# A change to a kernel

A Trainium2 kernel in raw Bass. Each change is traced through the code before it is run; then its result is given, and at the end why.

## The inputs

From the reference program:

~~~python
D_MODEL = 1024
BATCH = 1
SEQ = 512
DEPTH = 2
N_META = 16
HG_HEADS = 8
HG_KDIM = 128
HG_VDIM = 128
HG_WIDTH = HG_HEADS * HG_VDIM
HG_QK_WIDTH = HG_HEADS * HG_KDIM
CHUNK = 16
AT_HEADS = 8
AT_HEAD_DIM = 64
AT_WIDTH = AT_HEADS * 2 * AT_HEAD_DIM
MIX_WIDTH = HG_WIDTH + AT_WIDTH
Q_BLOCK = 128
ROPE_THETA = 10000.0
NORM_EPS = 1e-6
F_FLOOR = 1e-30
IN_COLS = (HG_QK_WIDTH, HG_QK_WIDTH, HG_QK_WIDTH, HG_WIDTH, HG_WIDTH,
           AT_WIDTH, AT_WIDTH, AT_WIDTH, AT_WIDTH)
IN_WIDTH = 9216
kernel_name = "hymba_hgrn2_diffattn_encoder"
_drawn_inputs = setup_inputs
def setup_inputs(seed: int = 0) -> dict:
    key = jax.random.key(seed)
    ks = jax.random.split(key, 10)
    f32 = jnp.float32
    return {
        "x": jax.random.normal(ks[0], (BATCH, SEQ, D_MODEL), f32),
        "meta_tokens": jax.random.normal(ks[1], (N_META, D_MODEL), f32),
        "norm_g": 1.0 + 0.02 * jax.random.normal(ks[2], (DEPTH, D_MODEL), f32),
        "w_in": jax.random.normal(ks[3], (DEPTH, D_MODEL, IN_WIDTH), f32) * D_MODEL ** -0.5,
        "hg_lb_logits": jax.random.normal(ks[4], (DEPTH, 2, HG_QK_WIDTH), f32),
        "hg_norm_g": 1.0 + 0.02 * jax.random.normal(ks[5], (DEPTH, HG_VDIM), f32),
        "diff_lambda": 0.1 * jax.random.normal(ks[6], (DEPTH, 4, AT_HEAD_DIM), f32),
        "diff_subln_g": 1.0 + 0.02 * jax.random.normal(ks[7], (DEPTH, 2 * AT_HEAD_DIM), f32),
        "w_out": jax.random.normal(ks[8], (DEPTH, MIX_WIDTH, D_MODEL), f32) * MIX_WIDTH ** -0.5,
        "final_norm_g": 1.0 + 0.02 * jax.random.normal(ks[9], (D_MODEL,), f32),
    }
def setup_inputs(seed=0):
    import zlib
    import numpy as np
    out = dict(_drawn_inputs(seed))
    spreads = {}
    factors = {'hg_norm_g': 4.737, 'diff_subln_g': 6.23, 'final_norm_g': 2.855}
    for name, (base, spread) in spreads.items():
        noise = np.random.default_rng([zlib.crc32(name.encode()), seed]).standard_normal(out[name].shape)
        drawn = base * np.exp(spread * noise) if base else spread * noise
        out[name] = jnp.asarray(drawn.astype(out[name].dtype))
    for name, factor in factors.items():
        out[name] = (out[name] * factor).astype(out[name].dtype)
    return out
~~~

## The kernel

This version passes the check below. Parts that the changes do not touch are left out, as marked.

~~~python
import math
from contextlib import ExitStack
import concourse.bass as bass
import numpy as np
from concourse import mybir
P = 128
DEPTH = 2
D_MODEL = 1024
N_META = 16
SEQ = 512
T = N_META + SEQ
HALF = T // 2
HG_HEADS = 8
AT_HEADS = 8
AT_HEAD_DIM = 64
HEADS = HG_HEADS + AT_HEADS
KT = D_MODEL // P
IN_TILES = 9216 // P
OUT_TILES = D_MODEL // P
NORM_EPS = 1e-6
# ... lines 21 to 26 stand in the diff
AT_TILES = ("aq", "ak", "av", "ag")
LAST = DEPTH - 1
SCALED = ("zf", "zb", "q", "v", "g", "av", "ag")
REAL_ONLY = ("q", "g", "aq", "ag", "outA", "outB", "outC")
STAGE_USE = {"zf": 0, "zb": 1, "g": 2, "aq": 0, "ak": 1, "ag": 2}
TOTALS_AT = {}
# ... lines 33 to 36 left out
TOTALS = _at
EARLY_TILES = 4
EARLY_K = KT - 1
def layer_units():
    units = []
    for c in range(HEADS):
        units += [(what, c, i, c - 1) for i, what in enumerate(HG_TILES if c < HG_HEADS else AT_TILES)]
# ... lines 44 to 49 left out
UNITS = layer_units()
LAYER_UNITS = len(UNITS)
FIRST_UNIT = {c: next(i for i, u in enumerate(UNITS) if u[1] == c and u[0] != "outA") for c in range(HEADS)}
# ... lines 53 to 61 left out
HG_STEPS = LEVELS + 5
# ... lines 63 to 73 left out
STACK_AFTER = {FIRST_UNIT[c] + (12 if c == HG_HEADS + 1 else 6): c - HG_HEADS for c in range(HG_HEADS, HEADS)}
def steps_of(c):
    return HG_STEPS if c < HG_HEADS else AT_STEPS
def mix_step(c):
    return HG_STEPS - 2 if c < HG_HEADS else 2 if c == HG_HEADS else 3
# ... lines 79 to 114 left out
def units_after(c, s):
    earlier, now = pieces_by(c, s - 2), pieces_by(c, s - 1)
    last = {i: at for at, (i, k) in enumerate(fed_pieces(c)) if k == pieces_per_unit(c) - 1}
    return [i for i, at in last.items() if earlier <= at < now]
# ... lines 119 to 128 left out
def gated_by(l, what, c):
    at = l * (3 * HG_HEADS + AT_HEADS)
    if what == "ag":
        return at + 3 * HG_HEADS + c - HG_HEADS + 1
    return at + 3 * c + STAGE_USE[what] + 1
def units_left(c):
    return units_after(c, steps_of(c)) if c >= 0 else ()
def landed():
    steps = {}
    for c in range(HEADS):
        for s in range(steps_of(c) + 1):
            for i in units_after(c, s):
                steps[i] = HG_STEPS * c + s
    return steps
LANDED = landed()
def raised():
    steps, taken = {}, set()
    for i, at in sorted(LANDED.items()):
        while at in taken:
            at += 1
        steps[i] = at
        taken.add(at)
    return steps
RAISED = raised()
def late_by(c, s, steps):
    return [i for i in LANDED if LANDED[i] + steps.get(UNITS[i][0], steps["any"]) == HG_STEPS * c + s]
def units_taken(c, s):
    return late_by(c, s, {"av": 0 if c == HG_HEADS else 1, "any": 0})
def units_gated(c, s):
    return [i for i in late_by(c, s, {"any": 1}) if UNITS[i][0] in ("zf", "zb", "g", "ag")]
def units_raised(c, s):
    return [i for i in RAISED if RAISED[i] == HG_STEPS * c + s]
def units_cut(c, s):
    return [i for i in RAISED if RAISED[i] + 1 == HG_STEPS * c + s]
def units_followed(c, s):
    wide = c == HG_HEADS
    return late_by(c, s, {"ak": 2 if wide else 1, "ag": 2 if wide else 3, "outA": 0, "outB": 0, "any": 2})
def split_turn(c, i):
# ... lines 167 to 172 stand in the diff
    f32r = mybir.dt.float32r
    i32 = mybir.dt.int32
# ... lines 175 to 182 stand in the diff
            return ctx.enter_context(nc.sbuf_tensor(name, shape, dt))
        def sem(name):
            return ctx.enter_context(nc.semaphore(name))
# ... lines 186 to 190 left out
        w_raw = sb("w_raw", [P, N_RAW, KT, P])
        w_hi = sb("w_hi", [P, N_CUT, KT, P], f32r)
        w_lo = sb("w_lo", [P, N_CUT, KT, P], f32r)
        masks = sb("masks", [P, LEVELS - 1, P], i32)
        ident = sb("ident", [P, P])
        ones = sb("ones", [P, P])
        cos_sin = sb("cos_sin", [P, 2, T])
        g_in = sb("g_in", [P, DEPTH, KT])
        g_final = sb("g_final", [P, KT])
        g_hg = sb("g_hg", [P, DEPTH])
        g_at = sb("g_at", [P, DEPTH])
        lb = sb("lb", [P, DEPTH, 2 * HG_HEADS])
        one_minus_lb = sb("one_minus_lb", [P, DEPTH, 2 * HG_HEADS])
        lb_work = sb("lb_work", [P, 4, 2 * HG_HEADS])
        lam_sum = sb("lam_sum", [P, DEPTH, 2])
        lam = sb("lam", [P, DEPTH])
# ... lines 207 to 218 left out
        q_stack = sb("q_stack", [P, 2, T], f32r)
        k_stack = sb("k_stack", [P, 2, T], f32r)
        k_low = sb("k_low", [P, 2, T], f32r)
# ... lines 222 to 228 stand in the diff
        state_b = sb("state_b", [P, N_CHUNKS, P])
        lam_in = state_f[:, :, :].rearrange("p a (b d) -> p a b d", b=2)
        lam_prod = state_b[:, 0:DEPTH, :].rearrange("p a (b d) -> p (a b) d", b=2)
        score = sb("score", [P, N_CHUNKS, P])
# ... lines 233 to 248 left out
        pair = ctx.enter_context(nc.psum_tensor("pair", [P, 2, 512], f32))
        far = ctx.enter_context(nc.psum_tensor("far", [P, 2, 512], f32))
        main, meta = far[:, 0, :], far[:, 1, :]
# ... lines 252 to 254 left out
        x_in = [sem(f"x_in{k}") for k in range(KT)]
        gain_in = sem("gain_in")
        raw_in = [sem(f"raw_in{i}") for i in range(N_RAW)]
# ... lines 258 to 263 left out
        evacuated = [sem(f"evacuated{i}") for i in range(2)]
# ... lines 265 to 271 left out
        near_done = sem("near_done")
        near_read = sem("near_read")
        k_copied = sem("k_copied")
        q_copied = sem("q_copied")
# ... lines 276 to 281 stand in the diff
        k_ready = sem("k_ready")
        kv_done = sem("kv_done")
        states_ready = sem("states_ready")
        o_done = sem("o_done")
        sq_ready = sem("sq_ready")
        o_taken = sem("o_taken")
# ... lines 288 to 335 left out
        def wait_tile(eng, n, k):
            tile = tile_order(n)[k]
            if n == 0:
                eng.wait_ge(x_in[tile], 16)
            elif tile < EARLY_TILES - 1:
                eng.wait_ge(last_added, (n - 1) * (EARLY_TILES - 1) + tile + 1)
            else:
                t = (n - 1) * LAYER_UNITS + (OUT_C if tile == EARLY_TILES - 1 else unit_of(tile))
                eng.wait_ge(evacuated[t % 2], evac_count(t))
# ... lines 345 to 347 left out
        def chunk(c):
            return slice(N_META + c * P, N_META + (c + 1) * P)
        def evac_count(t):
            return t // 2 + 1
        def result(t):
            return pair if t % LAYER_UNITS == THIRD_UNIT else proj[t % 2]
        def last_out(l, j):
            own = proj[(l * LAYER_UNITS + OUT_C) % 2]
            if l == LAST:
                return (pair, own)[j % 2][:, j // 2:j // 2 + 1, :]
            return (pair, own, far, pair)[j][:, :, :]
# ... lines 359 to 377 left out
        def normed(n):
            return slice(N_META if n == DEPTH else 0, T)
# ... lines 380 to 385 left out
        last_unit = DEPTH * LAYER_UNITS - 1
        def turned_out(j, half):
            other = 1 - last_unit % 2
            return ((pair[:, 0, :], pair[:, 1, :]), (main[:, :], proj[other][:, 1, :]),
                    (proj[other][:, 0, :], proj[1 - other][:, 0, :]), (pair[:, 0, :], pair[:, 1, :]))[j][half]
# ... lines 391 to 394 left out
        def halves_of(c, first, m, cols_at, n):
            at = ops[:, c % 2, first, cols_at:cols_at + n]
            return bass.AP(tensor=at.tensor, offset=at.offset,
                           ap=[[8 * T, P], [2 * m, n // (2 * m)], [T + m, 2], [1, m]])
        def moved_halves(c, first, m):
            at = 0 if m < N_META else N_META
            whole = halves_of(c, first, m, at, T - at)
            part, blocks, half, one = whole.ap
            return bass.AP(tensor=whole.tensor, offset=whole.offset, ap=[part, half, blocks, one])
        def own_dots():
            at = dots[:, 0, :]
            return bass.AP(tensor=at.tensor, offset=at.offset, ap=[at.ap[0], [2, T // 2], [T + 1, 2]])
        def next_dots():
            at = dots[:, 0, :]
            return bass.AP(tensor=at.tensor, offset=at.offset + 1, ap=[at.ap[0], [2, T // 2], [T - 1, 2]])
        def products_done(g, lv):
            return g * PRODUCTS + lv - 1
        def facing_totals(m, first):
            at = gate_f[:, :, 0:T] if m == 1 else totals[:, :, TOTALS_AT[m]:TOTALS]
            skip = 1 if m == N_META else 0
            n_pairs = (T if m < N_META else SEQ) // (2 * m)
            across = at.ap[1][0]
# ... lines 417 to 422 stand in the diff
            def stack_other(a):
                sp.wait_ge(stack_lo, 4 * a + 2)
                for comp, rows in enumerate(comps):
                    sp.dma_start(q_stack[comps[1 - comp], comp, :].bitcast(f32), gate_f[rows, 2, :])\
                        .then_inc(stacked, 16)
                sp.wait_ge(stack_hi, 4 * (a + 1))
# ... lines 429 to 437 stand in the diff
                if u == N_RAW:
                    for dst, src in ((ident[:, :], identity), (lb[:, :, :], lb_logits), (g_hg[:, :], hg_gain),
                                     (g_at[:, :], at_gain), (g_final[:, :], final_g),
                                     (lam_in[:, :, :, :], lambdas)):
                        sp.dma_start(dst, src).then_inc(consts_in, 16)
                if u == N_RAW + 1:
                    sp.dma_start(masks[:, :, :], level_masks).then_inc(masks_in, 16)
                    sp.dma_start(cos_sin[:, :, :], rope).then_inc(tables_in, 16)
                if u == LAYER_UNITS:
                    sp.wait_ge(stage_read, 3 * HEADS)
                    sp.dma_start(cos_sin[:, :, :], rope).then_inc(tables_in, 16)
                if u >= N_RAW:
                    sp.wait_ge(lo_cut, u - N_RAW + 1)
# ... lines 451 to 456 stand in the diff
                sp.dma_start(out_t[j], rows_out(j)).then_inc(out_stored, 16)
            sp.wait_ge(out_stored, 16 * N_CHUNKS)
        @block.gpsimd
        def _(pool):
# ... lines 461 to 466 left out
            pool.memset(cols[:, 7, :], 0.0).then_inc(pads_set, 1)
# ... lines 468 to 485 left out
            for l in range(DEPTH):
# ... lines 487 to 493 left out
        def _(act):
            own = [0]
            first_squares = [0]
            def step(ins):
                own[0] += 1
                ins.then_inc(act_step, 1)
                return own[0]
            def cut_high(u):
                act.wait_ge(raw_in[u % N_RAW], 16 * (u // N_RAW + 1))
                if u >= N_CUT:
                    act.wait_ge(unit_done, u - N_CUT + 1)
                act.activation(w_hi[:, u % N_CUT, :, :], w_raw[:, u % N_RAW, :, :], ACT.Copy)\
# ... lines 506 to 512 left out
            def cut_u_high(l, k):
                tile = tile_order(l)[k]
                if k == 0 and l > 0:
                    act.wait_ge(unit_done, (l - 1) * LAYER_UNITS + OUT_B)
# ... lines 517 to 519 left out
                act.activation(u_hi[:, tile, :], h[:, tile, :], ACT.Copy, scale=g_in[:, l, tile:tile + 1])\
# ... lines 521 to 525 left out
            def gain_out(k):
                tile = tile_order(DEPTH)[k]
                if k == 0:
                    act.wait_ge(stage_read, 3 * HEADS * DEPTH)
                wait_tile(act, DEPTH, k)
                act.activation(gained_out(tile), h[:, tile, N_META:T], ACT.Copy, scale=g_final[:, tile:tile + 1])\
                    .then_inc(gained, 1)
            def square_half(b):
                act.wait_ge(half_added, b + 1)
                if b == 0:
                    act.wait_ge(h_sq_added, DEPTH * (KT - 2) + KT - 4)
                tile = tile_order(DEPTH)[KT - 1]
                act.activation(decay[:, (KT - 1) % 4, h_half(b)], h[:, tile, h_half(b)], ACT.Square)\
                    .then_inc(half_squared, 1)
            def root_rows(j):
# ... lines 541 to 543 left out
                act.activation(rows_rms[:, j:j + 1], meta[:, j:j + 1], ACT.Sqrt,
                               bias=rows_base[:, j:j + 1]).then_inc(root_ready, 1)
            def scale_rows(j):
                act.wait_ge(rows_inv, j // 2 + 1)
                act.wait_ge(out_turned, 2 * j + 1)
                act.activation(rows_out(j)[:, 0, :], turned_out(j, 0), ACT.Copy, scale=rows_rms[:, j:j + 1])\
# ... lines 550 to 552 left out
            def raise_next(t):
                if t + N_CUT < DEPTH * LAYER_UNITS:
                    cut_high(t + N_CUT)
            def evacuate(l, i):
                what, c, j, _ = UNITS[i]
                t = l * LAYER_UNITS + i
                if what in ("aq", "ak"):
# ... lines 560 to 563 left out
                    act.activation(rows_of(l, what, stage[:, use % 2, 0, :]), grown(l, what, proj[t % 2]), ACT.Copy,
                                   scale=AT_HEAD_DIM ** -0.5 if what == "aq" else 1.0)\
                        .then_inc(evacuated[t % 2], 1)
            def gate(l, i):
                what, c, _, _ = UNITS[i]
                t = l * LAYER_UNITS + i
                use = (l * HEADS + c) * 3 + STAGE_USE[what]
                a, b = (stage[:, use % 2, x, tokens(l, what)] for x in range(2))
                if what in ("zf", "zb"):
                    d = 0 if what == "zf" else 1
                    row = d * HG_HEADS + c
                    act.wait_ge(evacuated[t % 2], evac_count(t))
# ... lines 576 to 582 left out
                    act.activation(ops[:, c % 2, (KF, KB)[d], :], b, ACT.Copy,
                                   scale=one_minus_lb[:, l, row:row + 1]).then_inc(k_scaled, 1)
                elif what in ("g", "ag"):
                    act.wait_ge(evacuated[t % 2], evac_count(t))
                    if what == "g":
                        act.activation(a, b, ACT.Sigmoid).then_inc(gated, 1)
                    else:
# ... lines 590 to 596 stand in the diff
                chunks = query_chunks(n // HEADS)
                for j in range(chunks):
                    rows = P if j < N_CHUNKS else N_META
                    ins = act.activation(o_rows[0:rows, j, :], o_rows[0:rows, j, :], ACT.Copy,
# ... lines 601 to 605 left out
            def copy_first_level(g):
# ... lines 607 to 609 left out
                act.activation(score[:, :, :], pair[:, 0, :].rearrange("p (c n) -> p c n", c=N_CHUNKS),
                               ACT.Copy).then_inc(level_read, 1)
            def raise_dots(g):
                act.wait_ge(dots_ready, 2 * (g + 1))
                act.activation(dots_hi[:, :, :], dots, ACT.Copy).then_inc(dots_raised, 1)
            def copy_keys(g, c, lv):
# ... lines 616 to 621 left out
                act.activation(dst, halves_of(c, KF, m, first, T - first), ACT.Copy).then_inc(k_copied, 1)
            def copy_queries(g, c, lv):
# ... lines 624 to 629 left out
                act.activation(dst, halves_of(c, QB, m, first, T - first), ACT.Copy).then_inc(q_copied, 1)
            def hgrn(l, c, s):
# ... lines 632 to 641 left out
                if s == TURN_KEYS:
                    copy_v(n)
                    act.wait_ge(k_turned, 2 * g + 1)
                    act.activation(cols[:, 0:4, :], pair[:, 0, :].rearrange("p (c n) -> p c n", c=4),
                                   ACT.Copy).then_inc(k_ready, 1)
                if s == TURN_KEYS + 1:
                    act.wait_ge(k_turned, 2 * g + 2)
                    step(act.activation(cols[:, 4:7, :],
                                        pair[:, 1, 0:3 * P].rearrange("p (c n) -> p c n", c=3), ACT.Copy))
                    act.activation(cols[0:N_META, 7, :], meta[0:N_META, 0:P], ACT.Copy)\
                        .then_inc(k_ready, 1)
                if s == HG_STEPS - 1:
# ... lines 654 to 657 left out
                    ins = act.activation(o_rows[:, 0:N_CHUNKS, :],
                                         main[:, :].rearrange("p (c n) -> p c n", c=4), ACT.Copy)
                    if chunks > N_CHUNKS:
                        step(ins)
                        ins = act.activation(o_rows[0:N_META, N_CHUNKS, :], meta[0:N_META, 0:P], ACT.Copy)
                    ins.then_inc(o_taken, 1)
                    act.wait_ge(o_taken, n + 1)
                    for j in range(chunks):
                        rows = P if j < N_CHUNKS else N_META
                        ins = act.activation(cols[0:rows, j, :], o_rows[0:rows, j, :], ACT.Square,
# ... lines 668 to 672 left out
            def copy_turned(a, j, chunks_before):
                rows = P if j < 4 else N_META
                act.wait_ge(p_turned, chunks_before + j + 1)
                step(act.activation(cols[:, 0:4, 0:rows],
                                    main[:, :].rearrange("p (c n) -> p c n", c=4)[:, :, 0:rows],
                                    ACT.Copy))
                act.activation(cols[0:N_META, 4, 0:rows], meta[0:N_META, 0:rows], ACT.Copy)\
                    .then_inc(pt_ready, 1)
            def attend(l, c, s):
# ... lines 682 to 696 left out
                if comp == 0 and 2 <= i < 2 + chunks:
# ... lines 698 to 704 left out
                    act.activation(o_rows[0:rows, j, :], meta[0:rows, 0:P], ACT.Copy, scale=inv)\
                        .then_inc(pv_read if j < chunks - 1 else o_taken, 1)
                    if j < chunks - 1:
                        act.wait_ge(pv_read, before(a, 4, AT_HEADS) + j + 1)
                    else:
                        act.wait_ge(o_taken, n + 1)
# ... lines 711 to 725 left out
            def round_mixed(l, c):
                n = l * HEADS + c
                if c >= HG_HEADS:
                    act.wait_ge(unit_done, l * LAYER_UNITS + OUT_A_END)
                act.wait_ge(mixed, n + 1)
                ts = tokens(l, "outA")
                act.activation(mix_hi[:, c % 8, ts], mixed_t[:, ts], ACT.Copy).then_inc(mix_hi_ready, 1)
# ... lines 733 to 805 left out
        def _(dve):
            own = [0]
            def step(ins):
                own[0] += 1
                ins.then_inc(dve_step, 1)
                return own[0]
# ... lines 812 to 843 left out
            def prepare_gains():
                dve.wait_ge(lb_exp, 2)
                for l in range(DEPTH):
# ... lines 847 to 856 left out
            def cut_low(u):
                dve.wait_ge(hi_cut, u + 1)
                dve.tensor_tensor(w_lo[:, u % N_CUT, :, :], w_raw[:, u % N_RAW, :, :],
                                  w_hi[:, u % N_CUT, :, :].bitcast(f32), ALU.subtract).then_inc(lo_cut, 1)
            def cut_after(l, units):
                for i in units:
                    if l * LAYER_UNITS + i + N_CUT < DEPTH * LAYER_UNITS:
                        cut_low(l * LAYER_UNITS + i + N_CUT)
# ... lines 865 to 874 left out
            def cut_u_low(l, k):
# ... lines 876 to 878 left out
                dve.scalar_tensor_tensor(u_lo[:, tile, :], h[:, tile, :], g_in[:, l, tile:tile + 1],
# ... lines 880 to 887 left out
            def evacuate(l, i):
# ... lines 889 to 891 left out
                t = l * LAYER_UNITS + i
# ... lines 893 to 908 left out
                else:
                    if l * HEADS + c > 0:
                        dve.wait_ge(v_turned, l * HEADS + c)
# ... lines 912 to 917 stand in the diff
                else:
                    dve.wait_ge(unit_done, last_unit + 1)
                tile = tile_order(DEPTH)[KT - 1]
                dve.tensor_tensor(h[:, tile, h_half(b)], h[:, tile, h_half(b)],
                                  proj[last_unit % 2][:, b, 0:SEQ // 2], ALU.add).then_inc(half_added, 1)
            def gain_half(b):
                tile = tile_order(DEPTH)[KT - 1]
# ... lines 925 to 927 left out
            def base_rows():
                dve.wait_ge(squares_summed, 1)
                dve.tensor_scalar(rows_base[:, :], main[:, 0:N_CHUNKS], D_MODEL * NORM_EPS, None, ALU.add)\
                    .then_inc(base_ready, 1)
            def invert_rows(b):
                dve.wait_ge(root_ready, DEPTH + 2 * (b + 1))
# ... lines 934 to 939 left out
            def follow(l, i):
                what, c, j, _ = UNITS[i]
                t = l * LAYER_UNITS + i
                n = l * HEADS + c
                if what in ("outA", "outB"):
                    dve.wait_ge(unit_done, t + 1)
                    sums = rows_of(l, what, h[:, j, :])
                    dve.tensor_tensor(sums, sums, grown(l, what, proj[t % 2]), ALU.add)\
                        .then_inc(evacuated[t % 2], 1)
# ... lines 949 to 951 left out
                if what == "outC":
                    for tile in range(EARLY_TILES):
                        first = l * LAYER_UNITS + unit_of(tile)
                        dve.wait_ge(evacuated[first % 2], evac_count(first))
# ... lines 956 to 960 left out
                        dve.tensor_tensor(sums, sums, grown(l, what, last_out(l, tile)), ALU.add)\
                            .then_inc(last_added if tile < EARLY_TILES - 1 else evacuated[t % 2], 1)
# ... lines 963 to 965 left out
                if what in ("aq", "ak"):
                    dve.wait_ge(evacuated[t % 2], evac_count(t))
# ... lines 968 to 1006 left out
            def copy_level(g, lv):
# ... lines 1008 to 1015 left out
                dve.copy_predicated(score[:, :, :], mask, src).then_inc(level_read, 1)
# ... lines 1017 to 1043 left out
            def start_operands(l, c):
# ... lines 1045 to 1052 left out
                dve.wait_ge(evacuated[t % 2], evac_count(t))
# ... lines 1054 to 1088 left out
            def chain_back(g):
# ... lines 1090 to 1093 left out
                at = TOTALS_AT[P]
# ... lines 1095 to 1099 left out
            def chain_forward(g):
                dve.wait_ge(kv_done, 2 * g + 2)
                w = step(dve.tensor_copy(state_f[:, 0, :], pair[:, 1, 0:P]))
                at = TOTALS_AT[P]
# ... lines 1104 to 1177 left out
            def row_max(a, i, comp):
                rows = P if i < 4 else N_META
                dve.wait_ge(s_done, 2 * before(a, 5, AT_HEADS) + 2 * i + comp + 1)
                dve.tensor_reduce(neg_max[0:rows, i % 2, comp:comp + 1], pair[0:rows, :, both],
# ... lines 1182 to 1209 left out
            dve.wait_ge(gain_in, 16)
            after(step(dve.tensor_scalar(g_in[:, :, :], g_in[:, :, :], math.sqrt(D_MODEL), None, ALU.mult)))
# ... lines 1212 to 1219 left out
            for u in range(2, N_CUT):
                cut_low(u)
            for l in range(DEPTH):
                invert_roots(l)
                for i in range(len(HG_TILES)):
# ... lines 1225 to 1228 left out
                        evacuate(l, 1)
                        prepare_lower_bounds()
                    if 1 <= i <= 2:
# ... lines 1232 to 1237 stand in the diff
                        for i in ahead:
                            follow(l, i)
                        if c == HG_HEADS:
                            cut_after(l, units_cut(c, s))
                        (hgrn if c < HG_HEADS else attend)(l, c, s)
                        if c == 0 and s == 1:
                            follow(l, len(HG_TILES) - 1)
# ... lines 1245 to 1247 left out
                            finish_turn(l, i)
                        for i in range(2):
                            if s == low_steps(l, c)[i] and HG_HEADS <= c + 1 < HEADS:
# ... lines 1251 to 1256 stand in the diff
                        if c != HG_HEADS:
                            cut_after(l, units_cut(c, s))
                scale_output(l * HEADS + HEADS - 1)
# ... lines 1260 to 1269 left out
                for i in range(OUT_C, LAYER_UNITS - (l == LAST)):
# ... lines 1271 to 1277 left out
            add_squares(DEPTH, KT - 2)
# ... lines 1279 to 1290 left out
        def _(pe):
            def piece(l, i, k):
                what, c, j, _ = UNITS[i]
                t = l * LAYER_UNITS + i
                if k == 0:
                    pe.wait_ge(lo_cut, t + 1)
                    if i == THIRD_UNIT:
                        if l > 0:
                            before_it = (l - 1) * LAYER_UNITS + OUT_C
                            pe.wait_ge(evacuated[before_it % 2], evac_count(before_it))
                    elif t >= 2:
                        pe.wait_ge(evacuated[t % 2], evac_count(t - 2))
# ... lines 1303 to 1312 left out
                wh, wl = w_hi[:, t % N_CUT, tile, :], w_lo[:, t % N_CUT, tile, :]
# ... lines 1314 to 1320 left out
            def last_piece(l, tile):
                t = l * LAYER_UNITS + OUT_C
                if tile == 0:
                    pe.wait_ge(lo_cut, t + 1)
                elif tile == 1:
                    pe.wait_ge(evacuated[t % 2], evac_count(t - 2))
                elif tile == EARLY_TILES - 1 and l < LAST:
                    pe.wait_ge(last_added, l * (EARLY_TILES - 1) + 1)
                wh, wl = w_hi[:, t % N_CUT, tile, :], w_lo[:, t % N_CUT, tile, :]
# ... lines 1330 to 1347 left out
            def warm_up():
                pe.wait_ge(ones_set, 1)
                for _ in range(WARM_UP):
                    pe.matmul(main[:, 0:P], ones[:, :], ones[:, :], start=True, stop=True)
            def half_piece(b, k):
                t = last_unit
                if b == k == 0:
                    pe.wait_ge(lo_cut, t + 1)
                    pe.wait_ge(evacuated[t % 2], evac_count(t - 2))
                wh, wl = w_hi[:, t % N_CUT, k, :], w_lo[:, t % N_CUT, k, :]
# ... lines 1358 to 1362 left out
            def sum_squared():
                pe.wait_ge(h_sq_added, (DEPTH + 1) * (KT - 2))
                for j in range(N_CHUNKS):
                    ins = pe.matmul(main[:, j:j + 1], sq[:, chunk(j)], ones[:, 0:1], start=True, stop=True)
                ins.then_inc(squares_summed, 1)
            def sum_last(b):
                pe.wait_ge(half_squared, b + 1)
                if b == 1:
                    pe.wait_ge(root_ready, DEPTH + 2)
                for j in range(2 * b, 2 * b + 2):
                    ins = pe.matmul(meta[:, j:j + 1], decay[:, (KT - 1) % 4, chunk(j)], ones[:, 0:1],
                                    start=True, stop=True)
                ins.then_inc(last_summed, 1)
            def turn_rows(j, halves_now=(0, 1)):
                for half in halves_now:
# ... lines 1378 to 1383 left out
                    if j == 2 and half == 0:
                        pe.wait_ge(evacuated[(last_unit - 1) % 2], evac_count(last_unit - 1))
                    if j == 3:
                        pe.wait_ge(out_by_dve if half else out_by_act, 1)
                    for tile in range(4 * half, 4 * half + 4):
                        at = (tile - 4 * half) * P
                        ins = pe.transpose(turned_out(j, half)[:, at:at + P],
                                           gained_out(tile)[:, j * P:(j + 1) * P], ident[:, :])
                    ins.then_inc(out_turned, 1)
            def turn_v(l, c):
                if l == 0 and c == 0:
                    pe.wait_ge(consts_in, 16 * 6)
                t = l * LAYER_UNITS + FIRST_UNIT[c] + (3 if c < HG_HEADS else 2)
# ... lines 1397 to 1404 stand in the diff
                    pe.wait_ge(parity_set, 1)
                if n > 0:
                    pe.wait_ge(o_taken, n)
                if n > 0 and n % HEADS == 0:
                    pe.wait_ge(mixed, n)
                pe.wait_ge(dots_cut, g + 1)
                for part, x in enumerate((dots_hi, dots_lo)):
                    for row in range(2):
                        first, last = part + row == 0, part + row == 2
                        if l < LAST:
                            pe.matmul(meta[0:N_META, N_META:2 * N_META], parity[:, row, 0:N_META],
                                      x[:, row, 0:N_META], start=first, stop=last)
                        ins = pe.matmul(main[:, :], parity[:, row, :], x[:, row, N_META:T],
                                        start=first, stop=last)
                ins.then_inc(near_done, 1)
            def level(l, g, c, lv):
# ... lines 1421 to 1424 left out
                if lv < META_LEVELS and l < LAST:
                    pe.matmul(meta[0:N_META, lv * N_META:(lv + 1) * N_META], k_level[:, lv % 2, 0:N_META],
                              q_level[:, lv % 2, 0:N_META], start=True, stop=True)
                for j in range(N_CHUNKS):
                    ins = pe.matmul(pair[:, lv % 2, j * P:(j + 1) * P], k_level[:, lv % 2, chunk(j)],
                                    q_level[:, lv % 2, chunk(j)], start=True, stop=True)
                ins.then_inc(level_done, 1)
            def turn_main(n):
                pe.wait_ge(o_scaled, n + 1)
                for j in range(N_CHUNKS):
                    ins = pe.transpose(main[:, j * P:(j + 1) * P], o_rows[:, j, :], ident[:, :])
                ins.then_inc(o_turned, 1)
            def turn_meta(n):
                if n // HEADS == LAST:
                    return
                pe.transpose(meta[:, 0:P], o_rows[:, N_CHUNKS, :], ident[:, :])\
                    .then_inc(o_turned, 1)
            def hgrn(l, c, s):
                n, g = l * HEADS + c, l * HG_HEADS + c
                if 3 <= s <= LEVELS:
                    if s == 3:
                        if n > 0:
                            pe.wait_ge(o_taken, n)
# ... lines 1448 to 1457 left out
                elif s == TURN_KEYS:
                    pe.wait_ge(k_widened, (g + 1) * TURNS)
                    pe.wait_ge(level_read, products_done(g, LEVELS - 2))
                    for j in range(N_CHUNKS):
                        ins = pe.transpose(pair[:, 0, j * P:(j + 1) * P], ops[:, c % 2, KB, chunk(j)],
                                           ident[:, :])
# ... lines 1464 to 1467 left out
                elif s == TURN_KEYS + 1:
                    pe.wait_ge(level_read, products_done(g, LEVELS - 1))
                    for j in range(N_CHUNKS - 1):
                        pe.transpose(pair[:, 1, j * P:(j + 1) * P], ops[:, c % 2, KF, chunk(j)], ident[:, :])
# ... lines 1472 to 1479 stand in the diff
                    pe.wait_ge(k_ready, 2 * g + 2)
# ... lines 1481 to 1487 stand in the diff
                elif s == HG_STEPS - 1:
                    pe.wait_ge(states_ready, g + 1)
                    if c > 0:
# ... lines 1491 to 1497 stand in the diff
                            pe.matmul(out, ops[:, c % 2, QB, chunk(j)], state_b[:, j + 1, :],
                                      start=False, stop=True)
                        else:
                            ins = done
                    if l < LAST:
                        out = meta[:, 0:P]
# ... lines 1504 to 1506 left out
            def attend(l, c, s):
# ... lines 1508 to 1515 left out
                if i < chunks:
                    rows = P if i < 4 else N_META
                    cs = chunk(i) if i < 4 else slice(0, N_META)
                    if s > 0:
                        pe.wait_ge(exp_done, 2 * chunks_before + s)
                    for b, keys in enumerate(halves):
                        pe.matmul(pair[0:rows, b, both], q_stack[:, comp, cs], k_stack[:, comp, keys],
                                  start=True, stop=False)
                        ins = pe.matmul(pair[0:rows, b, both], q_stack[:, comp, cs], k_low[:, comp, keys],
# ... lines 1525 to 1529 left out
                    pe.wait_ge(v_ready, n + 1)
                    turn_main(n - 1)
                    turn_meta(n - 1)
# ... lines 1533 to 1540 stand in the diff
                if comp == 1 and 1 <= i < 1 + chunks:
                    j = i - 1
                    rows = P if j < 4 else N_META
                    if j == 0:
# ... lines 1545 to 1549 left out
                    for kk in range(4):
                        pe.transpose(main[:, kk * P:kk * P + rows], p[:, chunk(kk)], ident[0:rows, 0:rows])
                    pe.transpose(meta[0:N_META, 0:rows], p[:, 0:N_META], ident[0:rows, 0:rows])\
                        .then_inc(p_turned, 1)
            for l in range(DEPTH):
                if l == 0:
                    warm_up()
                for i in range(len(HG_TILES)):
# ... lines 1558 to 1561 left out
                for c in range(HEADS):
                    for s in range(steps_of(c)):
# ... lines 1564 to 1567 left out
                pe.wait_ge(o_taken, (l + 1) * HEADS)
# ... lines 1569 to 1578 left out
                for i in range(OUT_C + 1, LAYER_UNITS - (l == LAST)):
# ... lines 1580 to 1596 left out
def packed_weights(w_in, w_out):
    units = np.empty((DEPTH * LAYER_UNITS, P, KT, P), w_in.dtype)
    turn = np.arange(P).reshape(2, 2, 32).transpose(0, 2, 1).reshape(P)
    group = {"q": 0, "zf": 1, "zb": 2, "v": 3, "g": 4, "aq": 5, "ak": 6, "av": 7, "ag": 8}
    for l in range(DEPTH):
        for i, (what, c, j, _) in enumerate(UNITS):
# ... lines 1603 to 1607 left out
            else:
                at = group[what] * D_MODEL + (c % HG_HEADS) * P
                tile = w_in[l][:, at:at + P]
                if what in ("aq", "ak"):
                    tile = tile[:, turn]
            units[l * LAYER_UNITS + i] = tile.reshape(KT, P, P).transpose(1, 0, 2)
    return units
def constants():
# ... lines 1616 to 1624 left out
    pair = (row % AT_HEAD_DIM) // 2
    rope[:, 0] = np.cos(ang)[pair]
    rope[:, 1] = np.sin(ang)[pair] * np.where(row % 2 == 0, -1.0, 1.0)[:, None]
    return masks, np.eye(P, dtype=np.float32), rope
def kernel(x, meta_tokens, norm_g, w_in, hg_lb_logits, hg_norm_g, diff_lambda, diff_subln_g,
# ... lines 1630 to 1632 left out
    x, meta_tokens, norm_g, w_in, w_out = (np.asarray(a) for a in (x, meta_tokens, norm_g, w_in, w_out))
# ... lines 1634 to 1659 left out
~~~

## The check

Each version is built for the chip and then run in the instruction-level simulator with its race detector on. The run must end, and the outputs must be finite and agree with the reference within bounds. A version can fail by a data race, a semaphore race, a deadlock, NaN or inf, wrong values, a read of memory that it has not written, or a refusal by the build. The simulator fills memory that was never written with NaN and refuses most reads of bytes that still belong to an earlier tile.

## Change 1, to the kernel above

~~~diff
--- before.py
+++ after.py
@@ -21,6 +21,10 @@
 F_FLOOR = 1e-30
 ROPE_THETA = 10000.0
 N_CHUNKS = SEQ // P
+N_RAW = 2
+N_CUT = 3
+BLOCK = 32
+N_BLOCKS = P // BLOCK
 LEVELS = 8
 META_LEVELS = 5
 HG_TILES = ("zf", "zb", "q", "v", "g")
@@ -167,6 +171,20 @@
     return c == HG_HEADS or c > HG_HEADS + 1 and UNITS[i][0] == "ak"
 def turns_finished(c, s):
     return [i for i in units_followed(c, s - 1) if UNITS[i][0] in ("aq", "ak") and split_turn(c + 1, i)]
+def value_unit(c):
+    return FIRST_UNIT[c] + (3 if c < HG_HEADS else 2)
+def values_taken():
+    return {c + 1: HG_STEPS * c + s for c in range(HEADS - 1) for s in range(HG_STEPS)
+            if value_unit(c + 1) in units_taken(c, s)}
+VALUES_TAKEN = values_taken()
+LAYER_STEPS = HEADS * HG_STEPS + 2
+def load_step(u):
+    l, i = divmod(u - N_RAW - N_CUT, LAYER_UNITS)
+    if i < len(HG_TILES):
+        return l * LAYER_STEPS - 1
+    if i in RAISED:
+        return l * LAYER_STEPS + min(RAISED[i] + 1, HEADS * HG_STEPS)
+    return l * LAYER_STEPS + HEADS * HG_STEPS
 def encoder_trunk(nc, x_t, w_units, norm_g, lb_logits, hg_gain, lambdas, at_gain, final_g,
                   level_masks, identity, rope, out_t):
     f32 = mybir.dt.float32
@@ -175,8 +193,6 @@
     ALU = mybir.AluOpType
     ACT = mybir.ActivationFunctionType
     X = mybir.AxisListType.X
-    N_RAW = 2
-    N_CUT = 3
     ctx = ExitStack()
     with ctx:
         def sb(name, shape, dt=f32):
@@ -222,7 +238,9 @@
         gates = sb("gates", [P, 2, T])
         dots_hi, dots_lo = q_stack, k_stack
         v_t = sb("v_t", [P, T])
-        v_main = sb("v_main", [P, N_CHUNKS, P])
+        v_blocks = sb("v_blocks", [P, N_CHUNKS * P])
+        v_rows = sb("v_rows", [P, N_BLOCKS, N_CHUNKS, BLOCK])
+        v_scratch = nc.dram_tensor("v_scratch", (P, N_BLOCKS, N_CHUNKS * BLOCK), f32, kind="Internal").ap()
         v_meta = sb("v_meta", [P, P])
         cols = sb("cols", [P, 2 * N_CHUNKS, P])
         state_f = sb("state_f", [P, N_CHUNKS, P])
@@ -276,6 +294,9 @@
         level_done = sem("level_done")
         level_read = sem("level_read")
         meta_read = sem("meta_read")
+        v_blocked = sem("v_blocked")
+        v_written = sem("v_written")
+        v_landed = sem("v_landed")
         v_turned = sem("v_turned")
         v_ready = sem("v_ready")
         k_turned = sem("k_turned")
@@ -417,6 +438,8 @@
             start, stride = (skip + 1, across - 1) if first == KF else (across + skip + 1, -across - 1)
             return bass.AP(tensor=at.tensor, offset=at.offset + start,
                            ap=[at.ap[0], [stride, 2], [2, n_pairs], [0, m]])
+        def v_main(j):
+            return v_rows[:, :, j, :]
         block = ctx.enter_context(nc.Block())
         @block.sync
         def _(sp):
@@ -429,9 +452,7 @@
                 for comp, rows in enumerate(comps):
                     sp.dma_start(k_stack[comps[1 - comp], comp, :].bitcast(f32),
                                  k_stack[rows, comp, :].bitcast(f32)).then_inc(stacked, 16)
-            sp.dma_start(g_in[:, :, :], norm_g).then_inc(gain_in, 16)
-            sp.dma_start(h[:, 0, :], x_t[:, 0, :]).then_inc(x_in[0], 16)
-            for u in range(DEPTH * LAYER_UNITS):
+            def load(u):
                 if u == 1:
                     for k in range(1, KT):
                         sp.dma_start(h[:, k, :], x_t[:, k, :]).then_inc(x_in[k], 16)
@@ -451,6 +472,40 @@
                 sp.dma_start(w_raw[:, u % N_RAW, :, :], w_units[u]).then_inc(raw_in[u % N_RAW], 16)
                 if u % LAYER_UNITS in STACK_AFTER:
                     stack_other(u // LAYER_UNITS * AT_HEADS + STACK_AFTER[u % LAYER_UNITS])
+            def loads_until(u, at):
+                while u < DEPTH * LAYER_UNITS and load_step(u) <= at:
+                    load(u)
+                    u += 1
+                return u
+            def write_values(n):
+                sp.wait_ge(v_blocked, n + 1)
+                if n > 0:
+                    sp.wait_ge(v_landed, 16 * n)
+                for i in range(N_BLOCKS):
+                    sp.dma_start(v_scratch[:, i, :].rearrange("(j c) x -> c j x", j=N_BLOCKS),
+                                 v_blocks[i * BLOCK:(i + 1) * BLOCK, :].rearrange("c (j x) -> c j x", j=N_BLOCKS))\
+                        .then_inc(v_written, 16)
+            def read_values(n):
+                sp.wait_ge(v_written, 16 * N_BLOCKS * (n + 1))
+                if n > 0:
+                    sp.wait_ge(o_taken, n)
+                sp.dma_start(v_rows[:, :, :, :].rearrange("p i h r -> p (i h r)"),
+                             v_scratch.rearrange("p i x -> p (i x)")).then_inc(v_landed, 16)
+            sp.dma_start(g_in[:, :, :], norm_g).then_inc(gain_in, 16)
+            sp.dma_start(h[:, 0, :], x_t[:, 0, :]).then_inc(x_in[0], 16)
+            u = 0
+            for l in range(DEPTH):
+                u = loads_until(u, l * LAYER_STEPS - 1)
+                write_values(l * HEADS)
+                for c in range(HEADS):
+                    for s in range(steps_of(c)):
+                        at = HG_STEPS * c + s
+                        if s == 1:
+                            read_values(l * HEADS + c)
+                        if c + 1 < HEADS and at == VALUES_TAKEN[c + 1] + 1:
+                            write_values(l * HEADS + c + 1)
+                        u = loads_until(u, l * LAYER_STEPS + at)
+                u = loads_until(u, l * LAYER_STEPS + HEADS * HG_STEPS)
             for j in range(N_CHUNKS):
                 sp.wait_ge(out_by_act, j + 1)
                 sp.wait_ge(out_by_dve, j + 1)
@@ -590,7 +645,6 @@
                         act.activation(a, b, ACT.Tanh, scale=0.5).then_inc(gated, 1)
             def copy_v(n):
                 act.wait_ge(v_turned, n + 1)
-                step(act.activation(v_main[:, :, :], main[:, :].rearrange("p (c n) -> p c n", c=4), ACT.Copy))
                 act.activation(v_meta[0:N_META, :], meta[0:N_META, 0:P], ACT.Copy).then_inc(v_ready, 1)
             def scale_output(n):
                 act.wait_ge(o_inv_ready, n + 1)
@@ -912,6 +966,14 @@
                     dst = v_t[:, :]
                 dve.tensor_tensor(rows_of(l, what, dst), grown(l, what, result(t)), rows_of(l, what, rms_inv),
                                   ALU.mult).then_inc(evacuated[t % 2], 1)
+            def block_values(l, c):
+                t, n = l * LAYER_UNITS + value_unit(c), l * HEADS + c
+                dve.wait_ge(evacuated[t % 2], evac_count(t))
+                if n > 0:
+                    dve.wait_ge(v_written, 16 * N_BLOCKS * n)
+                dve.transpose(v_blocks[:, :].rearrange("p (j h r) -> p h j r", j=N_BLOCKS, r=BLOCK),
+                              v_t[:, N_META:T].rearrange("p (h j c) -> p h j c", h=N_CHUNKS, c=BLOCK))\
+                    .then_inc(v_blocked, 1)
             def add_half(b):
                 if b == 0:
                     dve.wait_ge(half_done, 1)
@@ -1232,6 +1294,7 @@
                         follow(l, i - 1)
                     if i == 2:
                         start_operands(l, 0)
+                block_values(l, 0)
                 for c in range(HEADS):
                     for s in range(steps_of(c)):
                         ahead = [i for i in units_followed(c, s) if UNITS[i][0] in ("outA", "outB")]
@@ -1251,6 +1314,8 @@
                                 stack_low(l * AT_HEADS + c + 1 - HG_HEADS, i)
                         for i in units_taken(c, s):
                             evacuate(l, i)
+                        if c + 1 < HEADS and HG_STEPS * c + s == VALUES_TAKEN[c + 1]:
+                            block_values(l, c + 1)
                         for i in units_followed(c, s):
                             if i not in ahead:
                                 follow(l, i)
@@ -1397,8 +1462,6 @@
                 pe.wait_ge(evacuated[t % 2], evac_count(t))
                 if l * HEADS + c > 0:
                     pe.wait_ge(o_taken, l * HEADS + c)
-                for j in range(N_CHUNKS):
-                    pe.transpose(main[:, j * P:(j + 1) * P], v_t[:, chunk(j)], ident[:, :])
                 pe.transpose(meta[0:N_META, 0:P], v_t[:, 0:N_META], ident[:, :]).then_inc(v_turned, 1)
             def near_level(l, g, n):
                 if g == 0:
@@ -1472,8 +1535,9 @@
                     pe.transpose(meta[0:N_META, 0:P], ops[:, c % 2, KF, 0:N_META], ident[:, :])\
                         .then_inc(k_turned, 1)
                     pe.wait_ge(k_ready, 2 * g + 1)
+                    pe.wait_ge(v_landed, 16 * (n + 1))
                     for j in range(N_CHUNKS):
-                        ins = pe.matmul(pair[:, 0, j * P:(j + 1) * P], cols[:, j, :], v_main[:, j, :],
+                        ins = pe.matmul(pair[:, 0, j * P:(j + 1) * P], cols[:, j, :], v_main(j),
                                         start=True, stop=True)
                     ins.then_inc(kv_done, 1)
                 elif s == TURN_KEYS + 2:
@@ -1481,7 +1545,7 @@
                     pe.matmul(pair[:, 1, 0:P], cols[:, 7, :], v_meta[:, :], start=True, stop=True)
                     for j in range(N_CHUNKS - 1):
                         ins = pe.matmul(pair[:, 1, (j + 1) * P:(j + 2) * P], cols[:, 4 + j, :],
-                                        v_main[:, j, :], start=True, stop=True)
+                                        v_main(j), start=True, stop=True)
                     ins.then_inc(kv_done, 1)
                     if c > 0:
                         turn_meta(n - 1)
@@ -1491,7 +1555,7 @@
                         pe.wait_ge(mixed, n)
                     for j in range(N_CHUNKS):
                         out = main[:, j * P:(j + 1) * P]
-                        pe.matmul(out, score[:, j, :], v_main[:, j, :], start=True, stop=False)
+                        pe.matmul(out, score[:, j, :], v_main(j), start=True, stop=False)
                         done = pe.matmul(out, ops[:, c % 2, QF, chunk(j)], state_f[:, j, :], start=False,
                                          stop=(j == 3))
                         if j < 3:
@@ -1533,8 +1597,10 @@
                 if comp == 0 and 2 <= i < 2 + chunks:
                     j = i - 2
                     pe.wait_ge(pt_ready, chunks_before + j + 1)
+                    if j == 0:
+                        pe.wait_ge(v_landed, 16 * (n + 1))
                     for kk in range(4):
-                        pe.matmul(meta[:, 0:P], cols[:, kk, :], v_main[:, kk, :],
+                        pe.matmul(meta[:, 0:P], cols[:, kk, :], v_main(kk),
                                   start=(kk == 0), stop=False)
                     pe.matmul(meta[:, 0:P], cols[:, 4, :], v_meta[:, :],
                               start=False, stop=True).then_inc(pv_done, 1)
~~~

### Trace

1. The diff in order.
- Module constants: N_RAW=2, N_CUT=3 move up, BLOCK=32, N_BLOCKS=4.
- New step tables `VALUES_TAKEN`, `load_step`; LAYER_STEPS = 16*13+2 = 210.
- `v_main` (2 KiB per partition) becomes `v_blocks`, `v_rows` and DRAM `v_scratch`.
- Semaphores `v_blocked`, `v_written`, `v_landed`.
- `v_main(j)` becomes a view `v_rows[:, :, j, :]`.
- SP: the plain load loop becomes step-scheduled loads with `write_values` and `read_values`.
- ACT: `copy_v` loses the copy out of `main`.
- DVE: `block_values` added, called after the layer's first units and at `VALUES_TAKEN`.
- PE: `turn_v` keeps only the meta transpose; readers of v wait on `v_landed`.

2. Is the data layout right? DVE transposes 32x32 blocks, as the Trainium skill's VectorE page states. Input token = 128h+32j+c, channel = 32i+r. Output lands at partition 32i+c, column 128j+32h+r. The write DMA for block i maps `"c (j x) -> c j x"` to `v_scratch[32j+c, i, 32h+r]`. For token 300: h=2, j=1, c=12; channel 70: i=2, r=6. `v_blocks[76, 198]` goes to `v_scratch[44, 2, 70]`. The read gives `v_rows[44, 2, 2, 6]`, and `v_main(2)` at partition 44, column 2*32+6 = 70, is token 256+44 = 300, channel 70. The layout is right, and 4 writes of 32x4x128 fill all 128x4x128 of the scratch.

3. Are the access patterns legal? The transpose moves [128,4,4,32] on both sides, fp32, SBUF to SBUF, one partition dimension and three free ones. Each DMA steps partitions only in its SBUF side's dim 0, which the Trainium skill's DMA page requires; `(j c)` is split on the DRAM side. The moving operand [128,4,32] has 128 columns, matching a 128-column output. No illegal operand is evident.

4. Is `v_blocks` overwritten too soon? `dve.wait_ge(v_written, 16 * N_BLOCKS * n)`: n=1 waits 64, n=16 waits 1024, n=31 waits 1984. Write n cannot start before `v_blocked` passes, so exactly the 4n earlier DMAs can supply the count. Four DMAs share the semaphore, but both waits ask for the full total. That closes both the data hazard and the semaphore doubt.

5. Is `v_scratch` reused safely? Write n waits `v_landed` 16n, so read n-1 has landed. Read n waits `v_written` 64(n+1). For n=0 it is 64, for n=31 it is 2048. DRAM order rests on full completion counts, not queue order.

6. Is `v_rows` overwritten while PE reads it? Read n waits `o_taken` n. For HGRN heads that increment follows ACT's read of `main` after the last `v_main(j)` product; for attention heads it rides the last chunk's evacuation. PE matmuls complete in program order, so head n-1's readers are finished. In the other direction, PE waits `v_landed` 16(n+1) at TURN_KEYS+1 and in `attend` at j==0. Later reads at TURN_KEYS+2 and HG_STEPS-1 sit behind that wait on the same queue. Every element was written first.

7. `v_t`: does the transpose read finished data, and can the next evacuation overrun it? `block_values` waits `evacuated[t % 2]` at `evac_count(t)`. The next write of `v_t` is DVE's own `tensor_tensor`, queued after the transpose, and it still waits `v_turned` for the PE meta reader. Between the two, DVE waits for increments of its own later instructions in this kernel, so the overwrite does not pass the read.

8. What went with the removed lines? `turn_v` keeps its waits on `evacuated` and `o_taken`, and the meta transpose still raises `v_turned`. `copy_v` still reads `meta` and raises `v_ready`. The removed `step(...)` lowers ACT's counter, but the increment and `own[0]` move together, so the returned numbers stay consistent where shown. `main` has one writer and one reader fewer, both gone together, so no new collision appears.

9. Can SP, now blocked by v waits, starve the weights? The load of u waits `lo_cut` u-1, which is unit u-2. Unit u-2 is cut low at the step of i=u-5, i.e. RAISED[i]+1, exactly `load_step`. ACT needs raw unit u when raising i=u-3; RAISED skips taken values, so RAISED[u-3] >= RAISED[u-5]+2, one step after the load at least. First trip: u=0..4 give negative l, step at most -2; u=5..9 give -1, so ten loads precede `write_values(0)`. Layer 1: u = LAYER_UNITS+5.. give 209, issued before `write_values(16)`. Tail units give 208, issued after the head loop.

10. Can `read_values` close a cycle? At (c,1) it waits `o_taken` n, raised at the latest in head c-1's last step, 13c-1. Work up to that step needs only loads with `load_step` below it, already issued. DVE's wait for write n-1 concerns an SP action from the previous head. `stack_other` may hold SP within head c-1 for the stacking of head c, but that stacking needs no v of head c. PE asks for `v_landed` of head c only from s=4 in attention (comp 0, i=2) and at TURN_KEYS+1 in HGRN.

11. Is every write issued? `at == VALUES_TAKEN[c + 1] + 1` would be missed if v were taken at s=12. HGRN v is the fourth of five units feeding into a head, near s=10 of 13; av is third of four, delayed one. The deciding `fed_pieces` lines are left out; the printed order puts the value unit before the last unit of the head, leaving room. A missing key would raise at import, so the table itself was built to hold all 15 heads.

12. The net SBUF growth is 2 KiB per partition; the total cannot be formed from the printed lines.

13. The riskiest new access is the refill of `v_rows` under PE's last reads; `sp.wait_ge(o_taken, n)` closes it. The remaining doubts are the unseen feeding schedule (a hang) and the builder's acceptance of the strided transpose. Nothing printed leads to a failure, so the forecast is that the version passes.

Verdict before the run: it passes the check (chance of passing: 77 in 100).

### Result

The version passed the check. It also gave the right result on a Trainium2 chip.

## Why change 1 passed

A near version deadlocked:

~~~text
DeadlockException: Deadlock detected!
simulate(): machine quiescent with 7 timeline(s) still parked — deadlock:
  Core 0: DVE waits for ACT, ACT waits for DVE.
  Core 0: DVE is stuck at I-5502 (EventSemaphore, just before kernel.py:972): evacuated0 (Sem120) is 21 and must be >= 22. ACT I-1864 (Activation, kernel.py:617) would add 1, but comes 17 instructions after I-1840, where ACT is stuck; 67 more instructions would add to it.
  Core 0: ACT is stuck at I-1840 (Activation, kernel.py:784): mixed (Sem153) is 6 and must be >= 7. DVE I-5513 (TensorScalarPtr, kernel.py:1201) would add 1, but comes 6 instructions after I-5502, where DVE is stuck; 25 more instructions would add to it.
[cut]
~~~

From that version to this one:

~~~diff
--- before.py
+++ after.py
@@ -174,6 +174,8 @@
 def value_unit(c):
     return FIRST_UNIT[c] + (3 if c < HG_HEADS else 2)
-def values_taken(c):
-    return LANDED[value_unit(c)] + (1 if c > HG_HEADS else 0)
+def values_taken():
+    return {c + 1: HG_STEPS * c + s for c in range(HEADS - 1) for s in range(HG_STEPS)
+            if value_unit(c + 1) in units_taken(c, s)}
+VALUES_TAKEN = values_taken()
 LAYER_STEPS = HEADS * HG_STEPS + 2
 def load_step(u):
@@ -501,5 +503,5 @@
                         if s == 1:
                             read_values(l * HEADS + c)
-                        if c + 1 < HEADS and at == values_taken(c + 1) + 1:
+                        if c + 1 < HEADS and at == VALUES_TAKEN[c + 1] + 1:
                             write_values(l * HEADS + c + 1)
                         u = loads_until(u, l * LAYER_STEPS + at)
@@ -1313,5 +1315,5 @@
                         for i in units_taken(c, s):
                             evacuate(l, i)
-                        if c + 1 < HEADS and HG_STEPS * c + s == values_taken(c + 1):
+                        if c + 1 < HEADS and HG_STEPS * c + s == VALUES_TAKEN[c + 1]:
                             block_values(l, c + 1)
                         for i in units_followed(c, s):
~~~

`block_values` could most easily have broken at its place in DVE's own queue. It opens with `dve.wait_ge(evacuated[t % 2], evac_count(t))`, and the value unit's increment comes from DVE's own `evacuate`. So the rule, from the code, is that the evacuation must be issued before that wait. `VALUES_TAKEN` is built from `units_taken` itself, and in the step loop `block_values` follows `for i in units_taken(c, s): evacuate(l, i)`, so the two cannot part.

The near version rebuilt the delay as `1 if c > HG_HEADS else 0`, with `c` the value's head. `units_taken` uses `"av": 0 if c == HG_HEADS else 1`, with `c` the head being run, one lower. Head 8, run under `c` = 7, is taken one step late there, but the formula gave 0. DVE then waited one step before its own evacuation. Head 9 was off the other way, one step late.

The message fits: DVE needs `evacuated0` at 22, which is unit 42, the only even unit of that count (42 // 2 + 1 = 22). ACT waits for `mixed` 7, an increment 6 instructions behind the DVE wait. The message lists ACT I-1864 as a possible adder; the increment due for the value unit is DVE's own evacuation, queued behind its wait.

The trace in hindsight. Steps 4 to 6 closed reuse of `v_blocks`, `v_scratch` and `v_rows`. Step 7 quotes the `evacuated` wait but never checks that DVE issues its increment earlier, which is where the near version hung.

Step 11 is false twice. "av is third of four, delayed one": for head 9, run under `c == HG_HEADS`, the delay is 0. "A missing key would raise at import": the comprehension just omits the key, and `VALUES_TAKEN[c + 1]` would raise later, while the kernel is built.

Step 11's "near s=10 of 13" and step 10's attention mapping and work ordering rest on left-out lines. The result settles the feeding-schedule and strided-transpose doubts.

To carry over. When a change adds a wait on an engine for an increment that the same engine issues, check for every head, especially at the switch between head kinds, that the increment comes earlier in that queue. Check which head an index means when a schedule is restated by a second formula.
